# A change to a kernel

A Trainium2 kernel in raw Bass. Each change is traced through the code before it is run; then its result is given, and at the end why.

## The inputs

From the reference program:

~~~python
D_MODEL = 1024
BATCH = 1
SEQ = 512
DEPTH = 1
DEC_BATCH = 8
DEC_SEQ = 8
PAST_LEN = 4096
PAGE_SIZE = 128
D_CONV = D_MODEL // 2
CONV_W = 31
N_HEADS = 4
HEAD_DIM = D_MODEL // N_HEADS
D_MLSTM = N_HEADS * HEAD_DIM
D_FF = -(-8 * D_MODEL // (3 * 256)) * 256
CHUNK = 64
EPS = 1e-6
D_IN = 2 * D_CONV + 4 * D_MLSTM + 2 * N_HEADS + 2 * D_MODEL
kernel_name = "hybrid_conformer_mlstm_decode_step"
_drawn_inputs = setup_inputs
def setup_inputs(seed: int = 0) -> dict:
    key = jax.random.key(seed)
    ks = jax.random.split(key, 24)
    f32 = jnp.float32
    nrm = lambda k, shape, s: jax.random.normal(k, shape, f32) * s
    f_off = 2 * D_CONV + 4 * D_MLSTM + N_HEADS
    b_in = nrm(ks[5], (DEPTH, D_IN), 0.02)
    b_in = b_in.at[:, f_off:f_off + N_HEADS].add(3.0)
    return {
        "x_prompt": nrm(ks[0], (BATCH, SEQ, D_MODEL), 1.0),
        "x_sample": nrm(ks[1], (DEC_BATCH, DEC_SEQ, D_MODEL), 1.0),
        "cache_conv": nrm(ks[2], (DEPTH, DEC_BATCH, CONV_W - 1, D_CONV), 0.5),
        "state_mlstm_C": nrm(ks[3], (DEPTH, DEC_BATCH, N_HEADS, HEAD_DIM, HEAD_DIM), 0.05),
        "state_mlstm_n": nrm(ks[4], (DEPTH, DEC_BATCH, N_HEADS, HEAD_DIM), 0.1),
        "state_mlstm_m": nrm(ks[6], (DEPTH, DEC_BATCH, N_HEADS), 0.5),
        "g_mix_norm": 1.0 + nrm(ks[7], (DEPTH, D_MODEL), 0.02),
        "w_in": nrm(ks[8], (DEPTH, D_MODEL, D_IN), D_MODEL ** -0.5),
        "b_in": b_in,
        "w_dwconv": nrm(ks[9], (DEPTH, CONV_W, D_CONV), CONV_W ** -0.5),
        "b_dwconv": nrm(ks[10], (DEPTH, D_CONV), 0.02),
        "g_conv_norm": 1.0 + nrm(ks[11], (DEPTH, D_CONV), 0.02),
        "b_conv_norm": nrm(ks[12], (DEPTH, D_CONV), 0.02),
        "w_conv_out": nrm(ks[13], (DEPTH, D_CONV, D_MODEL), D_CONV ** -0.5),
        "g_mlstm_norm": 1.0 + nrm(ks[14], (DEPTH, D_MLSTM), 0.02),
        "w_out": nrm(ks[15], (DEPTH, D_MODEL, D_MODEL), D_MODEL ** -0.5),
        "g_ffn_norm": 1.0 + nrm(ks[16], (DEPTH, D_MODEL), 0.02),
        "w_ffn_in": nrm(ks[17], (DEPTH, D_MODEL, 2 * D_FF), D_MODEL ** -0.5),
        "w_ffn_out": nrm(ks[18], (DEPTH, D_FF, D_MODEL), D_FF ** -0.5),
        "g_final": 1.0 + nrm(ks[19], (D_MODEL,), 0.02),
    }
def setup_inputs(seed=0):
    import zlib
    import numpy as np
    out = dict(_drawn_inputs(seed))
    spreads = {}
    factors = {'b_dwconv': 4.055,
     'g_conv_norm': 6.853,
     'b_conv_norm': 8.0,
     'g_mlstm_norm': 8.0,
     'g_ffn_norm': 4.145,
     'g_final': 2.835}
    for name, (base, spread) in spreads.items():
        noise = np.random.default_rng([zlib.crc32(name.encode()), seed]).standard_normal(out[name].shape)
        drawn = base * np.exp(spread * noise) if base else spread * noise
        out[name] = __import__('jax').numpy.asarray(drawn.astype(out[name].dtype))
    for name, factor in factors.items():
        out[name] = (out[name] * factor).astype(out[name].dtype)
    return out
~~~

## The kernel

This version passes the check below. Parts that the changes do not touch are left out, as marked.

~~~python
from contextlib import ExitStack
import numpy as np
import concourse.bass as bass
from concourse import mybir
F32 = mybir.dt.float32
F32R = mybir.dt.float32r
ALU = mybir.AluOpType
ACT = mybir.ActivationFunctionType
P = 128
D = 1024
KT = D // P
TP, TS = 512, 64
T = TP + TS
HALF = T // 2
SB, SL = 8, 8
# ... lines 16 to 20 left out
NB = TP // P
# ... lines 22 to 27 left out
GROUPS = (8, 6, 8)
# ... lines 29 to 41 left out
V_GFFN = V_GMIX + KT
# ... lines 43 to 77 left out
PLAIN = 4
# ... lines 79 to 81 left out
KH = KT // 2
WB = KH * P
LAST_G = len(GROUPS) - 1
# ... lines 85 to 89 left out
ROUNDS, OUT_AT, _q = [], [], 0
# ... lines 91 to 101 left out
SECONDS = [sum(_n // 2 for _n in GROUPS[:_g + 1]) for _g in range(len(GROUPS))]
def is_in(i):
    return 0 <= i < NR and ROUNDS[i][0] == "in"
def is_out(i):
    return 0 <= i < NR and ROUNDS[i][0] == "out"
def place_of(i):
    g, k = tile_of(ROUNDS[i][1])
    kh = GROUPS[g] // 2
    return ("first", g, k) if k < kh else ("second", g, k - kh)
def is_held(i):
    return is_in(i) and i + 1 in OUT_AT and OUT_AT.index(i + 1) < LAST_G
def ins_before(i):
    return sum(is_in(k) for k in range(i))
def outs_before(i):
    return sum(is_out(k) for k in range(i))
def seconds_before(i):
    return sum(is_in(k) and place_of(k)[0] == "second" for k in range(i))
def firsts_before(i):
    return PLAIN + sum(is_in(k) and place_of(k)[0] == "first" for k in range(i))
# ... lines 121 to 125 left out
class Tally:
    def __init__(self, eng, sem):
        self.eng, self.sem, self.n, self.turn = eng, sem, 0, 0
# ... lines 129 to 131 left out
    def settle(self, back=0):
        self.eng.wait_ge(self.sem, self.turn + (self.n - back))
# ... lines 134 to 138 left out
def build(nc, xT, vecs, gate_w, gate_b, cache, w_cgcv, w_head, w_ga, w_co, w_o, w_fi, w_fp, w_fo0, w_fo1, w_fo2,
          st_c, st_n, st_m, y, conv_p, conv_s, cn_p, m_p, c_s, n_s, m_s):
    with ExitStack() as ctx:
# ... lines 142 to 147 left out
        def sem(name):
            return ctx.enter_context(nc.semaphore(name))
# ... lines 150 to 164 left out
        tmp = sb("tmp", [2, T])
# ... lines 166 to 255 left out
        BLK = 2 * KH * HALF
# ... lines 257 to 264 left out
        hid_a, hid_a32 = split_blocks("hid_a", 5, [KH, HALF], pool_base + 4 * 4 * BLK)
        sum2, sum2_32 = split_blocks("sum2", 1, [WB], pool_base + 4 * 9 * BLK)
        assert pool_base + 4 * (9 * BLK + 2 * WB) <= nc.sbuf_usable_end
        hid_b, hid_b32 = split_blocks("hid_b", 2, [KH, HALF], h_base)
# ... lines 269 to 274 left out
        COLS = {"nB11": (cols_a, cols_a32, 0), "B21": (cols_a, cols_a32, 1), "nT2": (cols_a, cols_a32, 2),
# ... lines 276 to 281 left out
        def ccols(name, part):
            t, _, k = COLS[name]
            return t[:, k, part, :, :]
        def csum(name):
            _, t, k = COLS[name]
# ... lines 287 to 393 left out
        plain_product = sem("plain_product_ready")
        chunk_loaded = [sem(f"chunk_loaded{s}") for s in range(2)]
        a11_a12_hi = sem("a11_a12_hi_ready")
        a11_a12_lo = sem("a11_a12_lo_ready")
# ... lines 398 to 401 left out
        s2_hi = sem("s2_hi_ready")
        s2_lo = sem("s2_lo_ready")
        s4_sum = sem("s4_sum_ready")
# ... lines 405 to 410 left out
        p_done = {n: sem(f"product_{n}_done") for n in ("P1", "P2", "P3", "P4", "P5", "P6", "P7")}
        snapped = sem("running_sum_copied")
        mid_read = sem("p5_read")
        set_free = sem("bank_set_read")
        gate_left_ready = sem("pair_gate_left_ready")
        gate_right_ready = sem("pair_gate_right_ready")
        psilu_ready = sem("pair_silu_ready")
        tile_ready = sem("gated_tile_ready")
        first_sum = sem("first_half_tile_sum_ready")
        first_hi = sem("first_half_tile_hi_ready")
        first_lo = sem("first_half_tile_lo_ready")
        held_copied = sem("held_tile_right_copied")
        held_hi = sem("held_tile_left_hi_ready")
        held_lo = sem("held_tile_left_lo_ready")
        second_sum = sem("second_half_tile_sums_ready")
        second_hi = sem("second_half_tile_hi_ready")
# ... lines 427 to 432 stand in the diff
        y_ready = sem("y_ready")
        y_pool_ready = sem("y_pool_ready")
        xfin_ready = sem("x_times_final_gain_ready")
        y_stored = sem("y_stored")
        acc_zero = sem("acc_zero")
# ... lines 438 to 442 left out
        def _(sp):
            for s in (slot_read[0], slot_read[1], act_read, dve_read, gb_used, cp_free):
                sp.sem_inc(s, START)
# ... lines 446 to 490 left out
        def _(pool):
# ... lines 492 to 496 left out
            for k in range(1, KT, 2):
                pool.wait_ge(sq_ready, k + 1)
                if k == 1:
                    pool.tensor_copy(hf[:, 0, :], tmp[:, 1, :]).then_inc(sq_added_odd, 1)
                else:
                    pool.wait_ge(sq_added_odd, k // 2)
                    pool.tensor_tensor(hf[:, 0, :], hf[:, 0, :], tmp[:, 1, :], ALU.add).then_inc(sq_added_odd, 1)
# ... lines 504 to 602 left out
        def _(act):
# ... lines 604 to 684 left out
            with act.Fori(0, NH) as h:
# ... lines 686 to 744 left out
                for k in range(2):
                    use(CP_USE + k)
                    act.activation(cp[:, k, :], bank(CP_USE + k)[:, 0:VE], ACT.Copy).then_inc(act_read, 1)
# ... lines 748 to 763 left out
            for j in range(CT):
# ... lines 765 to 767 left out
                act.activation(tmp[:, j % 2, :], conv[:, j, :], ACT.Square).then_inc(csq_ready, 1)
# ... lines 769 to 772 left out
            for j in range(CT):
# ... lines 774 to 779 left out
                act.activation(c_hi[:, j, :], conv[:, j, :], ACT.Copy).then_inc(chi_ready, 1)
# ... lines 781 to 785 left out
            with act.Fori(0, N_CO // 2) as i:
                for p in range(2):
                    for o in range(2):
                        j = i * 4 + (2 * p + o)
                        act.wait_ge(m_ready, j + 1)
                        act.activation(row(m_hi, j), row(merged, j), ACT.Copy).then_inc(mhi_ready, 1)
                        if o == 0:
                            split_hi(i + (U_CO + 2) // 2, p)
            def squares(i):
                for s in range(2):
                    act.wait_ge(slot_read[s], i + (C_O + 1))
                    act.wait_ge(sq_added, i * 2 + (SQ1 + s - 1))
                    act.activation(tmp[:, s, :], row(x, i * 2 + s), ACT.Square).then_inc(sq_ready, 1)
                    act.activation(row(h_hi, i * 2 + s), row(x, i * 2 + s), ACT.Copy,
                                   scale=vcol(i * 2 + (V_GFFN + s))).then_inc(hhi_ready, 1)
# ... lines 801 to 806 left out
            def plain_silu(p):
                act.wait_ge(slot_read[PLAIN_SLOTS[p][0]], PLAIN_FREE[p][0] + 1)
                act.activation(tmp[:, p % 2, :], tmp[:, p % 2, :], ACT.Silu).then_inc(silu_ready, 1)
            def input_hi(name, sem_, count, src, scale=1.0):
                act.wait_ge(sem_, count)
                act.activation(ccols(name, 0), src, ACT.Copy, scale=scale).then_inc(ccols_hi, 1)
            def hi_a11_a12(i):
                act.wait_ge(chunk_loaded[i % 2], 16 * (i // 2 + 1))
                if i == 0:
                    act.wait_ge(unit_done, U_END - 1)
                else:
                    act.wait_ge(p_done["P2"], i)
                n = half_of(i) * P
                act.activation(main[:, 0:4:2, 0, 0:n], blocks_of(i)[:, 1:4:2, :], ACT.Copy).then_inc(a11_a12_hi, 1)
            def hi_s1_s3(i):
                act.wait_ge(s1_s3_sum, i + 1)
                n = half_of(i) * P
                act.activation(main[:, 1:4:2, 0, 0:n], main_32[:, 1:4:2, 1, 0:n], ACT.Copy).then_inc(s1_s3_hi, 1)
            def hi_s2(i):
                act.wait_ge(s2_sum, i + 1)
                n = half_of(i) * P
                act.activation(sum2[:, 0, 0, 0:n], sum2_32[:, 0, 1, 0:n], ACT.Copy).then_inc(s2_hi, 1)
            def hi_a22_s4(i):
                act.wait_ge(s4_sum, i + 1)
                if i:
                    act.wait_ge(p_done["P3"], i)
                else:
                    act.wait_ge(unit_done, U_END)
                n = half_of(i) * P
                act.activation(late[:, 0:2, 0, 0:n], blocks_of(i)[:, 0:4:3, :], ACT.Copy).then_inc(a22_s4_hi, 1)
            def gate(i, b):
                return hf[:, i % 2, b * HALF:b * HALF + HALF]
            def snap_p1(i):
                act.wait_ge(p_done["P1"], i + 1)
                if i < 2:
                    act.wait_ge(plain_product, PLAIN - 1 + i)
                else:
                    act.wait_ge(set_free, i - 1)
                    if is_out(i - 2):
                        act.wait_ge(x_step, 5 * outs_before(i - 1))
                    else:
                        act.wait_ge(tile_ready, ins_before(i - 1))
                act.activation(gate(i, 0), ps[:, 3 * (i % 2), 0:HALF], ACT.Copy).then_inc(snapped, 1)
            def snap_u2(i):
                act.wait_ge(p_done["P6"], i + 1)
                act.activation(gate(i, 1), ps[:, 3 * (i % 2), 0:HALF], ACT.Copy).then_inc(snapped, 1)
            def snap_u3(i):
                act.wait_ge(p_done["P7"], i + 1)
                act.activation(tmp[:, i % 2, 0:HALF], ps[:, 3 * (i % 2), 0:HALF], ACT.Copy).then_inc(snapped, 1)
            def pair_silu(i):
# ... lines 857 to 862 stand in the diff
            def held_tile_hi(n):
                act.wait_ge(tile_ready, ins_before(OUT_AT[n]))
                act.wait_ge(s1_s3_sum, OUT_AT[n] + KT // 2 + 1)
                act.activation(hid_a32[:, 3, 1, 0, :], acc[:, HALF:T], ACT.Copy).then_inc(held_copied, 1)
                act.activation(hid_a[:, 0, 0, 0, :], acc[:, 0:HALF], ACT.Copy).then_inc(held_hi, 1)
                act.wait_ge(first_sum, FIRSTS[n] + 1)
                act.activation(hid_a[:, 1, 0, 0, :], hid_a32[:, 2, 1, 0, :], ACT.Copy).then_inc(first_hi, 1)
            def second_tile_hi(i):
                _, g, k = place_of(i)
                act.wait_ge(tile_ready, ins_before(i + 1))
                act.activation(hid_b[:, 0:2, 0, k, :], hid_b32[:, 0:2, 1, k, :], ACT.Copy).then_inc(second_hi, 1)
            def second_sums_tile_hi(i):
                _, g, k = place_of(i)
                act.wait_ge(second_sum, 2 * (seconds_before(i) + 1))
                act.activation(hid_a[:, 2:5, 0, k, :], hid_a32[:, 2:5, 1, k, :], ACT.Copy).then_inc(second_sums_hi, 1)
            def row_squares(j, rows_done):
# ... lines 879 to 881 left out
                act.activation(x[:, j, :], x[:, j, :], ACT.Copy, scale=vcol(V_GFIN + j)).then_inc(xfin_ready, 1)
# ... lines 883 to 887 left out
            input_hi("B21", hn_ready, KT, normed(1, 0))
            plain_silu(1)
            input_hi("nB22", hn_ready, KT, normed(1, 1), -1.0)
            plain_hi(5)
            input_hi("nT2", csums_ready, 2, csum("nT2"))
            input_hi("T1", csums_ready, 2, csum("T1"))
            plain_hi(6)
            input_hi("nT3", csums_ready, 3, csum("nT3"))
            plain_silu(2)
            input_hi("nT4", csums_ready, 4, csum("nT4"))
# ... lines 898 to 905 stand in the diff
                    snap_p1(i)
                    hi_s2(i)
                    hi_s1_s3(i)
                else:
                    hi_s1_s3(i)
                    snap_p1(i)
# ... lines 912 to 937 stand in the diff
            snap_u3(NR - 1)
            row_squares(KT - 2, KT)
            row_squares(KT - 1, KT)
            deviation(3, sum_done, 3)
        @block.tensor
        def _(pe):
            def unit(u, s, w, occupied, hi, lo, nkt, ready=None):
                pe.wait_ge(lo_ready, u + 1)
                pe.wait_ge(slot_read[s], occupied)
                for k in range(nkt):
                    if ready is not None:
                        ready(k)
                    for wt, parts in ((w_hi, (hi, lo)), (w_lo, (hi,))):
                        for src in parts:
                            for b in range(2):
                                last = pe.matmul(ps[:, 2 * s + b, 0:HALF], wt[:, w, k * P:k * P + P],
                                                 src[:, k, b * HALF:b * HALF + HALF],
                                                 start=(k == 0 and wt is w_hi and src is hi),
                                                 stop=(k == nkt - 1 and wt is w_lo))
                last.then_inc(unit_done, 1)
            def mean(s, weights, src, done):
# ... lines 959 to 961 left out
                last.then_inc(done, 1)
# ... lines 963 to 1005 left out
            with pe.Fori(0, NH) as h:
# ... lines 1007 to 1029 left out
                for s in range(5):
                    use(S_USE + s)
                    t0, n, rows_ = (s * P, TP - s * P, P) if s < NB else (TP, TS, TS)
# ... lines 1033 to 1147 left out
            with pe.Fori(0, N_CO // 2) as i:
                for p in range(2):
                    pe.wait_ge(lo_ready, i * 2 + (U_CO + p + 1))
                    for o in range(2):
                        s = 2 * p + o
                        pe.wait_ge(slot_read[s], i + (C_CO, C_CO, C2_CO, C3_CO)[s])
                        for k in range(CT):
                            at = (o * CT + k) * P
                            for wt, parts in ((w_hi, (c_hi, c_lo)), (w_lo, (c_hi,))):
                                for src in parts:
                                    for b in range(2):
                                        last = pe.matmul(ps[:, 2 * s + b, 0:HALF], wt[:, p, at:at + P],
                                                         src[:, k, b * HALF:b * HALF + HALF],
                                                         start=(k == 0 and wt is w_hi and src is c_hi),
                                                         stop=(k == CT - 1 and wt is w_lo))
                        last.then_inc(unit_done if o else co_first, 1)
            two_units(U_O, C_O, m_hi, m_lo, KT, mlo_ready, 0)
            def ffn_input(k):
                if k == KT - 1:
                    pe.wait_ge(sq_added, SQ1 + KT)
                    pe.wait_ge(slot_read[0], C_NORM)
                    mean(0, mean_d, acc, sum_done)
                pe.wait_ge(h2lo_ready, k + 1)
# ... lines 1171 to 1181 stand in the diff
                                         stop=(k == kh - 1 and wp == 1), skip_group_check=True)
                last.then_inc(p_done[done], 1)
            def of_input(i, n):
                if i == 0:
                    pe.wait_ge(ccols_lo, n)
# ... lines 1187 to 1192 stand in the diff
                    pe.wait_ge(slot_read[0], C_NORM + 3)
                elif i == 1:
                    pe.wait_ge(slot_read[1], C_NORM + 2)
                    pe.wait_ge(slot_read[2], C2_FF + 2)
                else:
                    pe.wait_ge(set_free, i - 1)
                of_input(i, 1)
                of_tiles(i, first_lo, FIRSTS)
# ... lines 1201 to 1214 stand in the diff
                    pe.wait_ge(slot_read[1], C_NORM + 2)
                of_input(i, 4)
                product(i, "P5", "S1", "T1", 2, True)
            def p7(i):
                pe.wait_ge(snapped, 3 * i + 2)
                of_input(i, 5)
                product(i, "P7", "S3", "nT3", 0, False)
            def p4(i):
# ... lines 1223 to 1240 stand in the diff
                    p2(i)
                    if i:
                        p3(i - 1)
                    p6(i)
                    p5(i)
                p7(i)
            p4(NR - 1)
            p3(NR - 1)
# ... lines 1249 to 1252 left out
        def _(dve):
            steps = Tally(dve, dve_step)
            def split_lo(u, s):
                dve.wait_ge(hi_ready, u + 1)
                dve.tensor_tensor(w_lo[:, s, :], raw[:, s, :], w_hi[:, s, :].bitcast(F32), ALU.subtract)\
                    .then_inc(lo_ready, 1)
            def add_square(k):
                dve.wait_ge(sq_ready, k + 1)
                if k == 0:
                    dve.tensor_copy(acc[:, :], tmp[:, 0, :]).then_inc(sq_added, 1)
                else:
                    dve.wait_ge(sq_added, k // 2)
                    dve.tensor_tensor(acc[:, :], acc[:, :], tmp[:, 0, :], ALU.add).then_inc(sq_added, 1)
# ... lines 1266 to 1269 left out
            for k in range(KT):
                dve.wait_ge(x_loaded[k], 16)
                dve.wait_ge(xghi_ready, k + 1)
                dve.scalar_tensor_tensor(xg_lo[:, k, :], x[:, k, :], vcol(V_GMIX + k), xg_hi[:, k, :].bitcast(F32),
                                         ALU.mult, ALU.subtract).then_inc(xglo_ready, 1)
# ... lines 1275 to 1344 left out
            first = slice(TP, T, SL)
# ... lines 1346 to 1654 left out
            def input_lo(name, n, src, negated=False):
                dve.wait_ge(ccols_hi, n)
                if negated:
                    dve.scalar_tensor_tensor(ccols(name, 1), src, -1.0, ccols(name, 0).bitcast(F32),
                                             ALU.mult, ALU.subtract).then_inc(ccols_lo, 1)
# ... lines 1660 to 1662 left out
            def sums_1_3(i):
                dve.wait_ge(chunk_loaded[i % 2], 16 * (i // 2 + 1))
                if i:
                    dve.wait_ge(p_done["P7"], i)
                else:
                    dve.wait_ge(unit_done, U_END)
                n, r = half_of(i) * P, blocks_of(i)
                dve.tensor_tensor(main_32[:, 1:4:2, 1, 0:n], r[:, 0:2, :],
                                  r[:, 2, :].unsqueeze(1).broadcast_to([P, 2, n]), ALU.add).then_inc(s1_s3_sum, 1)
            def sum_2(i):
                dve.wait_ge(s1_s3_sum, i + 1)
                n = half_of(i) * P
                dve.scalar_tensor_tensor(sum2_32[:, 0, 1, 0:n], main_32[:, 1, 1, 0:n], -1.0, blocks_of(i)[:, 1, :],
                                         ALU.mult, ALU.subtract).then_inc(s2_sum, 1)
            def sum_4(i):
                dve.wait_ge(s2_sum, i + 1)
                dve.wait_ge(a11_a12_lo, i + 1)
                r = blocks_of(i)
                dve.tensor_tensor(r[:, 3, :], r[:, 3, :], sum2_32[:, 0, 1, 0:half_of(i) * P], ALU.subtract)\
                    .then_inc(s4_sum, 1)
            def lo_a11_a12(i):
                dve.wait_ge(a11_a12_hi, i + 1)
                n = half_of(i) * P
                dve.tensor_tensor(main[:, 0:4:2, 1, 0:n], blocks_of(i)[:, 1:4:2, :],
                                  main[:, 0:4:2, 0, 0:n].bitcast(F32), ALU.subtract).then_inc(a11_a12_lo, 1)
            def lo_s2(i):
                dve.wait_ge(s2_hi, i + 1)
                n = half_of(i) * P
                dve.tensor_tensor(sum2[:, 0, 1, 0:n], sum2_32[:, 0, 1, 0:n], sum2[:, 0, 0, 0:n].bitcast(F32),
                                  ALU.subtract).then_inc(s2_lo, 1)
            def lo_s1_s3(i):
                dve.wait_ge(s1_s3_hi, i + 1)
                dve.wait_ge(s2_sum, i + 1)
                n = half_of(i) * P
                dve.tensor_tensor(main[:, 1:4:2, 1, 0:n], main_32[:, 1:4:2, 1, 0:n],
                                  main[:, 1:4:2, 0, 0:n].bitcast(F32), ALU.subtract).then_inc(s1_s3_lo, 1)
            def lo_a22_s4(i):
                dve.wait_ge(a22_s4_hi, i + 1)
                n = half_of(i) * P
                dve.tensor_tensor(late[:, 0:2, 1, 0:n], blocks_of(i)[:, 0:4:3, :], late[:, 0:2, 0, 0:n].bitcast(F32),
                                  ALU.subtract).then_inc(a22_s4_lo, 1)
            def gate(i, b):
                return hf[:, i % 2, b * HALF:b * HALF + HALF]
            def bank_of(i, k):
                return ps[:, 3 * (i % 2) + k, 0:HALF]
            def up_right(i):
                up = tmp[:, i % 2, 0:HALF]
                dve.wait_ge(snapped, 3 * i + 3)
                dve.tensor_tensor(up, bank_of(i, 2), up, ALU.add).then_inc(mid_read, 1)
            def gate_left(i):
                dve.wait_ge(snapped, 3 * i + 1)
                dve.wait_ge(p_done["P2"], i + 1)
                dve.tensor_tensor(gate(i, 0), gate(i, 0), bank_of(i, 1), ALU.subtract).then_inc(gate_left_ready, 1)
            def gate_right(i):
                dve.wait_ge(p_done["P3"], i + 1)
                dve.tensor_tensor(gate(i, 1), bank_of(i, 2), gate(i, 1), ALU.add).then_inc(gate_right_ready, 1)
            def gated_tile(i):
                where, g, k = place_of(i)
                if is_held(i):
                    left, right = acc[:, 0:HALF], acc[:, HALF:T]
                elif where == "first":
                    left, right = hid_a32[:, 0, 1, k, :], hid_a32[:, 3, 1, k, :]
                else:
                    left, right = hid_b32[:, 0, 1, k, :], hid_b32[:, 1, 1, k, :]
                dve.wait_ge(psilu_ready, ins_before(i + 1))
                dve.wait_ge(mid_read, i + 1)
                if where == "first":
                    dve.scalar_tensor_tensor(left, bank_of(i, 0), -1.0, gate(i, 0), ALU.mult, ALU.mult)\
                        .then_inc(set_free, 1)
                    dve.tensor_tensor(right, tmp[:, i % 2, 0:HALF], gate(i, 1), ALU.mult).then_inc(tile_ready, 1)
                else:
                    dve.tensor_tensor(left, bank_of(i, 0), gate(i, 0), ALU.mult).then_inc(set_free, 1)
                    dve.scalar_tensor_tensor(right, tmp[:, i % 2, 0:HALF], -1.0, gate(i, 1), ALU.mult, ALU.mult)\
                        .then_inc(tile_ready, 1)
            def first_tile_sum(k):
                dve.tensor_tensor(hid_a32[:, 2, 1, k, :], hid_a32[:, 3, 1, k, :], hid_a32[:, 0, 1, k, :], ALU.add)\
                    .then_inc(first_sum, 1)
            def first_tile_lo(n, k):
                dve.wait_ge(first_hi, n + 1)
                dve.tensor_tensor(hid_a[:, 0:2, 1, k, :], hid_a32[:, 0:3:2, 1, k, :],
                                  hid_a[:, 0:2, 0, k, :].bitcast(F32), ALU.subtract).then_inc(first_lo, 1)
            def held_tile_sum(n):
                dve.wait_ge(s1_s3_sum, OUT_AT[n] + KT // 2 + 1)
                dve.wait_ge(tile_ready, ins_before(OUT_AT[n]))
                dve.wait_ge(set_free, OUT_AT[n])
                dve.tensor_tensor(hid_a32[:, 2, 1, 0, :], acc[:, HALF:T], acc[:, 0:HALF], ALU.add).then_inc(first_sum, 1)
            def held_tile_lo(n):
                dve.wait_ge(held_hi, n + 1)
                dve.tensor_tensor(hid_a[:, 0, 1, 0, :], acc[:, 0:HALF], hid_a[:, 0, 0, 0, :].bitcast(F32), ALU.subtract)\
                    .then_inc(held_lo, 1)
                dve.wait_ge(first_hi, FIRSTS[n] + 1)
                dve.tensor_tensor(hid_a[:, 1, 1, 0, :], hid_a32[:, 2, 1, 0, :], hid_a[:, 1, 0, 0, :].bitcast(F32),
                                  ALU.subtract).then_inc(first_lo, 1)
            def second_tile_sums(i):
                _, g, k = place_of(i)
                dve.wait_ge(tile_ready, ins_before(i + 1))
                dve.wait_ge(set_free, i + 1)
                dve.wait_ge(first_sum, (FIRSTS[g - 1] if g else 0) + k + 1)
                dve.wait_ge(held_copied, g)
                dve.tensor_tensor(hid_a32[:, 2:4, 1, k, :], hid_a32[:, 2:4, 1, k, :],
# ... lines 1763 to 1769 stand in the diff
                dve.wait_ge(second_hi, seconds_before(i) + 1)
# ... lines 1771 to 1776 stand in the diff
                dve.tensor_tensor(hid_a[:, 2:5, 1, k, :], hid_a32[:, 2:5, 1, k, :],
                                  hid_a[:, 2:5, 0, k, :].bitcast(F32), ALU.subtract).then_inc(second_sums_lo, 1)
            def x_half(i, r, b):
                return x[:, 2 * ROUNDS[i][2] + r, b * HALF:b * HALF + HALF]
            def x_wait(i, n):
                dve.wait_ge(x_step, 5 * outs_before(i) + n)
            def x_of_p2(i):
                dve.wait_ge(p_done["P2"], i + 1)
                x_half_ = x_half(i, 0, 0)
                dve.tensor_tensor(x_half_, x_half_, bank_of(i, 1), ALU.add).then_inc(x_p2, 1)
            def x_of_u3(i):
                dve.wait_ge(snapped, 3 * i + 3)
                dve.tensor_tensor(x_half(i, 1, 1), x_half(i, 1, 1), tmp[:, i % 2, 0:HALF], ALU.add).then_inc(x_step, 1)
            def x_of_p5(i):
                x_wait(i, 1)
                dve.wait_ge(p_done["P5"], i + 1)
                dve.tensor_tensor(x_half(i, 1, 1), x_half(i, 1, 1), bank_of(i, 2), ALU.add).then_inc(mid_read, 1)
            def x_of_p4(i):
                dve.wait_ge(p_done["P4"], i + 1)
                dve.tensor_tensor(x_half(i, 1, 0), x_half(i, 1, 0), bank_of(i, 0), ALU.add).then_inc(x_step, 1)
            def x_of_p1_u2(i):
# ... lines 1798 to 1800 left out
                dve.tensor_tensor(row_, row_, hf[:, i % 2, :], ALU.subtract).then_inc(x_step, 1)
            def x_of_p3(i):
                x_wait(i, 3)
                dve.wait_ge(p_done["P3"], i + 1)
                dve.tensor_tensor(x_half(i, 0, 1), x_half(i, 0, 1), bank_of(i, 2), ALU.subtract).then_inc(x_step, 1)
                x_wait(i, 4)
                dve.wait_ge(mid_read, i + 1)
                dve.sem_inc(set_free, 1)
                dve.sem_inc(x_step, 1)
                if ROUNDS[i][1] == LAST_G:
                    dve.sem_inc(x_row, 2)
# ... lines 1812 to 1827 left out
            input_sum(1, "T1", normed(0, 1), normed(0, 0), ALU.subtract)
            input_lo("B21", 2, normed(1, 0))
            input_sum(2, "nT2", csum("T1"), normed(1, 1), ALU.subtract)
# ... lines 1831 to 1833 left out
            input_sum(3, "nT3", normed(0, 1), normed(1, 1), ALU.subtract)
            input_sum(4, "nT4", normed(1, 0), csum("nT2"), ALU.add)
            plain_lo(6)
            plain_gate(2)
            input_lo("nT2", 4, csum("nT2"))
            input_lo("T1", 5, csum("T1"))
            plain_up(2)
            plain_lo(7)
            plain_scale(2)
            input_lo("nT3", 6, csum("nT3"))
# ... lines 1844 to 1860 stand in the diff
                if i - 4 in OUT_AT[:LAST_G]:
                    held_tile_sum(OUT_AT.index(i - 4))
# ... lines 1863 to 1870 stand in the diff
                    plain_up(3)
# ... lines 1872 to 1917 stand in the diff
                    dve.memset(acc[:, :], 0.0).then_inc(acc_zero, 1)
                    dve.wait_ge(acc_zero, 2)
                if i > OUT_AT[LAST_G]:
                    add_row_square(2 * (i - 1 - OUT_AT[LAST_G]))
                    add_row_square(2 * (i - 1 - OUT_AT[LAST_G]) + 1)
# ... lines 1923 to 1930 left out
            for b in range(2):
                half = rs[:, b * HALF:(b + 1) * HALF]
# ... lines 1933 to 2013 left out
~~~

## The check

Each version is built for the chip and then run in the instruction-level simulator with its race detector on. The run must end, and the outputs must be finite and agree with the reference within bounds. A version can fail by a data race, a semaphore race, a deadlock, NaN or inf, wrong values, a read of memory that it has not written, or a refusal by the build. The simulator fills memory that was never written with NaN and refuses most reads of bytes that still belong to an earlier tile.

## Change 1, to the kernel above

~~~diff
--- before.py
+++ after.py
@@ -427,6 +427,15 @@
         second_lo = sem("second_half_tile_lo_ready")
         second_sums_hi = sem("second_half_tile_sums_hi_ready")
         second_sums_lo = sem("second_half_tile_sums_lo_ready")
+        end_left_silu = sem("last_tile_left_silu_ready")
+        end_right_silu = sem("last_tile_right_silu_ready")
+        end_left = sem("last_tile_left_ready")
+        end_left_hi = sem("last_tile_left_hi_ready")
+        end_left_lo = sem("last_tile_left_lo_ready")
+        end_sums_hi = sem("last_tile_nt2_nt3_hi_ready")
+        end_sums_lo = sem("last_tile_nt2_nt3_lo_ready")
+        end_rest_hi = sem("last_tile_nt4_right_hi_ready")
+        end_rest_lo = sem("last_tile_nt4_right_lo_ready")
         x_step = sem("x_step")
         x_p2 = sem("x_p2_added")
         x_row = sem("x_rows_ready")
@@ -857,6 +866,26 @@
                 act.wait_ge(gate_left_ready, ins_before(i + 1))
                 act.wait_ge(gate_right_ready, ins_before(i + 1))
                 act.activation(hf[:, i % 2, :], hf[:, i % 2, :], ACT.Silu, scale=-1.0).then_inc(psilu_ready, 1)
+            def end_left_silu_of(i):
+                act.wait_ge(gate_left_ready, ins_before(i + 1))
+                act.activation(gate(i, 0), gate(i, 0), ACT.Silu, scale=-1.0).then_inc(end_left_silu, 1)
+            def end_right_silu_of(i):
+                act.wait_ge(gate_right_ready, ins_before(i + 1))
+                act.activation(gate(i, 1), gate(i, 1), ACT.Silu, scale=-1.0).then_inc(end_right_silu, 1)
+            def end_tile_left_hi(i):
+                _, g, k = place_of(i)
+                act.wait_ge(end_left, 1)
+                act.activation(hid_b[:, 0, 0, k, :], gate(i, 0), ACT.Copy).then_inc(end_left_hi, 1)
+            def end_sums_tile_hi(i):
+                _, g, k = place_of(i)
+                act.wait_ge(second_sum, 2 * seconds_before(i) + 1)
+                act.activation(hid_a[:, 2:4, 0, k, :], hid_a32[:, 2:4, 1, k, :], ACT.Copy).then_inc(end_sums_hi, 1)
+            def end_rest_tile_hi(i):
+                _, g, k = place_of(i)
+                act.wait_ge(second_sum, 2 * seconds_before(i) + 2)
+                act.activation(hid_a[:, 4, 0, k, :], hid_a32[:, 4, 1, k, :], ACT.Copy).then_inc(end_rest_hi, 1)
+                act.wait_ge(tile_ready, ins_before(i + 1))
+                act.activation(hid_b[:, 1, 0, k, :], hid_b32[:, 1, 1, k, :], ACT.Copy).then_inc(end_rest_hi, 1)
             def first_tile_hi(n, k):
                 act.wait_ge(first_sum, n + 1)
                 act.activation(hid_a[:, 0:2, 0, k, :], hid_a32[:, 0:3:2, 1, k, :], ACT.Copy).then_inc(first_hi, 1)
@@ -898,8 +927,25 @@
             plain_hi(7)
             hi_a11_a12(0)
             plain_silu(3)
+            for k in range(PLAIN - 1):
+                first_tile_hi(k, k)
+            def last_turn(i):
+                snap_u3(i - 1)
+                hi_s1_s3(i)
+                snap_p1(i)
+                end_left_silu_of(i - 1)
+                hi_s2(i)
+                end_tile_left_hi(i - 1)
+                end_right_silu_of(i - 1)
+                end_sums_tile_hi(i - 1)
+                hi_a11_a12(i + 1)
+                snap_u2(i)
+                end_rest_tile_hi(i - 1)
+                hi_a22_s4(i)
             for i in range(NR):
-                last_turn = i == OUT_AT[LAST_G]
+                if i == OUT_AT[LAST_G]:
+                    last_turn(i)
+                    continue
                 if i:
                     snap_u3(i - 1)
                 if i == 0:
@@ -912,26 +958,19 @@
                     hi_s2(i)
                 if i - 4 in OUT_AT[:LAST_G]:
                     held_tile_hi(OUT_AT.index(i - 4))
-                if last_turn:
-                    pair_silu(i - 1)
-                    second_tile_hi(i - 1)
-                    second_sums_tile_hi(i - 1)
-                    hi_a22_s4(i)
                 if i + 1 < NR:
                     hi_a11_a12(i + 1)
-                if not last_turn:
-                    hi_a22_s4(i)
-                if is_in(i - 1) and not last_turn:
+                hi_a22_s4(i)
+                if i == 0:
+                    first_tile_hi(PLAIN - 1, PLAIN - 1)
+                snap_u2(i)
+                if is_in(i - 1):
                     pair_silu(i - 1)
-                snap_u2(i)
-                if is_in(i - 1) and place_of(i - 1)[0] == "second" and not last_turn:
-                    second_tile_hi(i - 1)
-                if is_in(i - 1) and place_of(i - 1)[0] == "second" and not last_turn:
-                    second_sums_tile_hi(i - 1)
-                elif is_in(i - 1) and not is_held(i - 1) and not last_turn:
-                    first_tile_hi(firsts_before(i - 1), place_of(i - 1)[2])
-                if i < PLAIN:
-                    first_tile_hi(i, i)
+                    if place_of(i - 1)[0] == "second":
+                        second_tile_hi(i - 1)
+                        second_sums_tile_hi(i - 1)
+                    elif not is_held(i - 1):
+                        first_tile_hi(firsts_before(i - 1), place_of(i - 1)[2])
                 if i > OUT_AT[LAST_G]:
                     row_squares(2 * (i - 1 - OUT_AT[LAST_G]), 2 * (i - 1 - OUT_AT[LAST_G]) + 2)
                     row_squares(2 * (i - 1 - OUT_AT[LAST_G]) + 1, 2 * (i - 1 - OUT_AT[LAST_G]) + 2)
@@ -1171,11 +1210,13 @@
             for j in range(2 * PLAIN):
                 unit(U_FF + j, PLAIN_SLOTS[j // 2][j % 2], j % 2, PLAIN_FREE[j // 2][j % 2], h_hi, h_lo, KT,
                      ready=ffn_input if j == 0 else None)
-            def product(i, done, rows_, cols_, bank_, first):
+            def product(i, done, rows_, cols_, bank_, first, last_tile=None):
                 at = 3 * (i % 2) + bank_
                 of = ccols if is_in(i) else chid
                 kh = half_of(i)
                 for k in range(kh):
+                    if last_tile is not None and k == kh - 1:
+                        pe.wait_ge(last_tile, 1)
                     for wp, cp_ in ((0, 0), (0, 1), (1, 0)):
                         last = pe.matmul(ps[:, at, 0:HALF], wrows(rows_, wp)[:, k * P:k * P + P], of(cols_, cp_)[:, k, :],
                                          start=(first and k == 0 and wp == 0 and cp_ == 0),
@@ -1187,6 +1228,13 @@
             def of_tiles(i, sem_, counts):
                 if i in OUT_AT:
                     pe.wait_ge(sem_, counts[OUT_AT.index(i)])
+            def of_second(i, sem_):
+                if i == OUT_AT[LAST_G]:
+                    pe.wait_ge(sem_, SECONDS[LAST_G] - 1)
+                elif i in OUT_AT:
+                    pe.wait_ge(sem_, SECONDS[OUT_AT.index(i)])
+            def of_last(i, sem_):
+                return sem_ if i == OUT_AT[LAST_G] else None
             def p1(i):
                 pe.wait_ge(a11_a12_lo, i + 1)
                 if i == 0:
@@ -1201,14 +1249,14 @@
                 product(i, "P1", "A11", "nB11", 0, True)
             def p2(i):
                 of_input(i, 2)
-                of_tiles(i, second_lo, SECONDS)
-                product(i, "P2", "A12", "B21", 1, True)
+                of_second(i, second_lo)
+                product(i, "P2", "A12", "B21", 1, True, of_last(i, end_left_lo))
             def p6(i):
                 pe.wait_ge(s2_lo, i + 1)
                 pe.wait_ge(snapped, 3 * i + 1)
                 of_input(i, 3)
-                of_tiles(i, second_sums_lo, SECONDS)
-                product(i, "P6", "nS2", "nT2", 0, False)
+                of_second(i, second_sums_lo)
+                product(i, "P6", "nS2", "nT2", 0, False, of_last(i, end_sums_lo))
             def p5(i):
                 pe.wait_ge(s1_s3_lo, i + 1)
                 if i == 0:
@@ -1223,18 +1271,18 @@
                 pe.wait_ge(a22_s4_lo, i + 1)
                 pe.wait_ge(snapped, 3 * i + 3)
                 of_input(i, 6)
-                product(i, "P4", "A22", "nT4", 0, False)
+                product(i, "P4", "A22", "nT4", 0, False, of_last(i, end_rest_lo))
             def p3(i):
                 pe.wait_ge(mid_read, i + 1)
                 of_input(i, 7)
-                product(i, "P3", "S4", "nB22", 2, False)
+                product(i, "P3", "S4", "nB22", 2, False, of_last(i, end_rest_lo))
             for i in range(NR):
                 p1(i)
                 if i:
                     p4(i - 1)
                 if i == OUT_AT[LAST_G]:
+                    p3(i - 1)
                     p5(i)
-                    p3(i - 1)
                     p2(i)
                     p6(i)
                 else:
@@ -1763,7 +1811,8 @@
                                   hid_b32[:, 1, 1, k, :].unsqueeze(1).broadcast_to([P, 2, HALF]), ALU.add)\
                     .then_inc(second_sum, 1)
                 dve.wait_ge(second_sum, 2 * seconds_before(i) + 1)
-                dve.tensor_tensor(hid_a32[:, 4, 1, k, :], hid_b32[:, 0, 1, k, :], hid_a32[:, 2, 1, k, :], ALU.add)\
+                left = gate(i, 0) if i + 1 == OUT_AT[LAST_G] else hid_b32[:, 0, 1, k, :]
+                dve.tensor_tensor(hid_a32[:, 4, 1, k, :], left, hid_a32[:, 2, 1, k, :], ALU.add)\
                     .then_inc(second_sum, 1)
             def second_tile_lo(i):
                 _, g, k = place_of(i)
@@ -1771,6 +1820,37 @@
                 dve.wait_ge(second_sum, 2 * seconds_before(i) + 2)
                 dve.tensor_tensor(hid_b[:, 0:2, 1, k, :], hid_b32[:, 0:2, 1, k, :], hid_b[:, 0:2, 0, k, :].bitcast(F32),
                                   ALU.subtract).then_inc(second_lo, 1)
+            def end_tile_left(i):
+                _, g, k = place_of(i)
+                dve.wait_ge(end_left_silu, 1)
+                dve.wait_ge(p_done["P4"], i + 1)
+                dve.tensor_tensor(gate(i, 0), bank_of(i, 0), gate(i, 0), ALU.mult).then_inc(end_left, 1)
+            def end_tile_left_lo(i):
+                _, g, k = place_of(i)
+                dve.wait_ge(end_left_hi, 1)
+                dve.tensor_tensor(hid_b[:, 0, 1, k, :], gate(i, 0), hid_b[:, 0, 0, k, :].bitcast(F32),
+                                  ALU.subtract).then_inc(end_left_lo, 1)
+            def end_tile_right(i):
+                _, g, k = place_of(i)
+                dve.wait_ge(end_right_silu, 1)
+                dve.wait_ge(mid_read, i + 1)
+                dve.wait_ge(end_left, 1)
+                dve.sem_inc(set_free, 1)
+                dve.scalar_tensor_tensor(hid_b32[:, 1, 1, k, :], tmp[:, i % 2, 0:HALF], -1.0, gate(i, 1),
+                                         ALU.mult, ALU.mult).then_inc(tile_ready, 1)
+            def end_sums_tile_lo(i):
+                _, g, k = place_of(i)
+                dve.wait_ge(end_sums_hi, 1)
+                dve.wait_ge(second_sum, 2 * seconds_before(i) + 2)
+                dve.tensor_tensor(hid_a[:, 2:4, 1, k, :], hid_a32[:, 2:4, 1, k, :],
+                                  hid_a[:, 2:4, 0, k, :].bitcast(F32), ALU.subtract).then_inc(end_sums_lo, 1)
+            def end_rest_tile_lo(i):
+                _, g, k = place_of(i)
+                dve.wait_ge(end_rest_hi, 2)
+                dve.tensor_tensor(hid_a[:, 4, 1, k, :], hid_a32[:, 4, 1, k, :], hid_a[:, 4, 0, k, :].bitcast(F32),
+                                  ALU.subtract)
+                dve.tensor_tensor(hid_b[:, 1, 1, k, :], hid_b32[:, 1, 1, k, :], hid_b[:, 1, 0, k, :].bitcast(F32),
+                                  ALU.subtract).then_inc(end_rest_lo, 1)
             def second_sums_tile_lo(i):
                 _, g, k = place_of(i)
                 dve.wait_ge(second_sums_hi, seconds_before(i) + 1)
@@ -1844,17 +1924,40 @@
             input_lo("nT4", 7, csum("nT4"))
             input_lo("nB22", 7, normed(1, 1), True)
             plain_gate(3)
+            dve.wait_ge(plain_product, PLAIN - 1)
+            steps.settle()
+            for k in range(PLAIN - 1):
+                first_tile_sum(k)
             lo_a11_a12(0)
+            for k in range(PLAIN - 1):
+                first_tile_lo(k, k)
+            def last_turn(i):
+                sums_1_3(i)
+                up_right(i - 1)
+                sum_2(i)
+                lo_s1_s3(i)
+                end_tile_left(i - 1)
+                gate_right(i - 1)
+                end_tile_left_lo(i - 1)
+                end_tile_right(i - 1)
+                second_tile_sums(i - 1)
+                lo_s2(i)
+                end_sums_tile_lo(i - 1)
+                sum_4(i)
+                x_of_p2(i)
+                lo_a11_a12(i + 1)
+                end_rest_tile_lo(i - 1)
+                lo_a22_s4(i)
             for i in range(NR):
-                last_turn = i == OUT_AT[LAST_G]
+                if i == OUT_AT[LAST_G]:
+                    last_turn(i)
+                    continue
                 sums_1_3(i)
                 if is_in(i - 1):
                     up_right(i - 1)
                 elif is_out(i - 1):
                     x_of_u3(i - 1)
                 sum_2(i)
-                if last_turn:
-                    lo_s1_s3(i)
                 sum_4(i)
                 if is_out(i - 1):
                     x_of_p5(i - 1)
@@ -1863,8 +1966,7 @@
                 lo_s2(i)
                 if is_out(i - 1):
                     x_of_p4(i - 1)
-                if not last_turn:
-                    lo_s1_s3(i)
+                lo_s1_s3(i)
                 if is_out(i - 1):
                     x_of_p1_u2(i - 1)
                 if i == 0:
@@ -1872,46 +1974,34 @@
                     plain_scale(3)
                     dve.wait_ge(plain_product, PLAIN)
                     steps.settle()
-                if last_turn:
-                    gate_right(i - 1)
-                    gated_tile(i - 1)
-                    second_tile_sums(i - 1)
-                    second_tile_lo(i - 1)
-                    second_sums_tile_lo(i - 1)
-                    lo_a22_s4(i)
-                    x_of_p2(i)
-                elif is_in(i):
+                    first_tile_sum(PLAIN - 1)
+                if is_in(i):
                     gate_left(i)
                 else:
                     x_of_p2(i)
-                if i < PLAIN:
-                    first_tile_sum(i)
                 if i + 1 < NR:
                     lo_a11_a12(i + 1)
                 if i - 4 in OUT_AT[:LAST_G]:
                     held_tile_lo(OUT_AT.index(i - 4))
-                if is_in(i - 1) and not last_turn:
+                if is_in(i - 1):
                     gate_right(i - 1)
                     lo_a22_s4(i)
                     gated_tile(i - 1)
                     if place_of(i - 1)[0] == "second":
                         second_tile_sums(i - 1)
                         second_tile_lo(i - 1)
+                        second_sums_tile_lo(i - 1)
                     elif not is_held(i - 1):
                         dve.wait_ge(tile_ready, ins_before(i))
                         dve.wait_ge(set_free, i)
                         first_tile_sum(place_of(i - 1)[2])
+                        first_tile_lo(firsts_before(i - 1), place_of(i - 1)[2])
                 elif is_out(i - 1):
                     x_of_p3(i - 1)
                     lo_a22_s4(i)
-                elif i == 0:
+                else:
                     lo_a22_s4(i)
-                if is_in(i - 1) and place_of(i - 1)[0] == "second" and not last_turn:
-                    second_sums_tile_lo(i - 1)
-                elif is_in(i - 1) and not is_held(i - 1) and not last_turn:
-                    first_tile_lo(firsts_before(i - 1), place_of(i - 1)[2])
-                if i < PLAIN:
-                    first_tile_lo(i, i)
+                    first_tile_lo(PLAIN - 1, PLAIN - 1)
                 if i == OUT_AT[LAST_G - 1] + KT // 2:
                     dve.wait_ge(held_lo, LAST_G)
                     dve.wait_ge(held_copied, LAST_G)
~~~

### Trace

1. Diff walk.
- Nine new semaphores: `end_left_silu` through `end_rest_lo`.
- ACT helpers split the pair silu and the hi copies of the last tile. They touch `hf`, `hid_b`, `hid_b32`, `hid_a` and `hid_a32`.
- ACT loop: three `first_tile_hi` calls move ahead of the loop, `last_turn(i)` becomes its own sequence, and `snap_u2` moves ahead of `pair_silu`.
- PE: `product` gains `last_tile`, `of_second` and `of_last` are added, and in round `OUT_AT[LAST_G]` the call `p3(i - 1)` precedes `p5(i)`.
- DVE helpers: `second_tile_sums` takes `left` from `gate(i, 0)` for the last tile, and six `end_*` functions are added.
- DVE loop: three first sums and first los move ahead of the loop, and there is a separate `last_turn(i)`.

2. Round numbers. `GROUPS = (8, 6, 8)` with `PLAIN = 4` leaves 18 input rounds, and there are 12 output rounds. With one held tile ahead of each of the first two output runs, `OUT_AT = [5, 15, 26]`, `NR = 30` and `SECONDS = [4, 7, 11]`. The `ROUNDS` builder is left out, but these counts fit `is_held` and `place_of`. Round 25 is then the last second-half tile, k = 3, in bank set 3..5. Round 26 uses banks 0..2.

3. Do the early first tiles wait in a cycle? DVE passes `plain_gate(3)`, waits `plain_product` 3, settles, then makes sums 0..2. ACT passes `plain_silu(3)`, which needs only earlier DVE work, then `first_tile_hi(0..2)` on `first_sum` 1..3. DVE `lo_a11_a12(0)` needs `a11_a12_hi` 1, issued on ACT before `plain_silu(3)`, and `first_tile_lo` needs `first_hi` 1..3. The chain advances. What previously occupied those `hid_a` bytes is in omitted lines, so that aliasing cannot be decided here.

4. Round 0. `first_tile_sum(3)` follows `plain_product` 4 and a settle. ACT's `first_tile_hi(3)` waits `first_sum` 4, and DVE's `first_tile_lo(3, 3)` waits `first_hi` 4. `second_tile_sums(0)`, in round 1, rewrites `hid_a32[:, 2:4, 1, 0, :]` after `first_tile_lo(0, 0)`, which itself waited for the ACT read.

5. Middle round, i = 10. Can `snap_u2(10)` ahead of `pair_silu(9)` clash? It writes `hf[:, 0, 288:576]`, while the silu works on `hf[:, 1, :]`. It waits P6(10), which needs `s2_lo` 11 and `snapped` 31; neither depends on that silu. No cycle.

6. PE in round 26: p1(26), p4(25), p3(25), p5(26), p2(26), p6(26). p3(25) needs `mid_read` 26, from `up_right(25)`, the second DVE call. p5(26) needs `s1_s3_lo` 27, the fourth. p2 needs `second_lo` 10, plus `end_left_lo` 1 before k = 3. p6 needs `s2_lo` 27 and `end_sums_lo`. All are reachable.

7. ACT against DVE in round 26, for deadlock. `end_left_silu_of(25)` waits `gate_left_ready` 18, met in round 25. DVE `end_tile_left` waits on it and on P4 26. `gate_right` waits P3 26. ACT then makes `end_left_hi` and, after `gate_right_ready` 18, `end_right_silu`. DVE makes `end_left_lo`, the right half, and sums 21 and 22. ACT `end_sums_hi` waits 2*10+1 = 21. `hi_a11_a12(27)` waits P2 27, `snap_u2(26)` waits P6 27, and `end_rest_tile_hi` waits `second_sum` 22 and `tile_ready` 18. No cycle is seen.

8. Is bank set 3..5 released too early by `dve.sem_inc(set_free, 1)`? Bank 3 was read by the instruction behind `end_left`, waited for directly. Bank 4's reader is covered by `gate_left_ready`, then `end_left_silu`. Bank 5's readers are covered by `mid_read` 26 and by `gate_right_ready` through `end_right_silu`. `set_free` becomes 26, which p1(27) needs.

9. Can `snap_p1(27)` overwrite `hf[:, 1, 0:288]` while `left = gate(i, 0)` is still needed? ACT first passes `end_rest_tile_hi`, whose `second_sum` 22 marks that sum's completion. It also passes `hi_a11_a12(27)`, behind P2 and thus `end_left_lo`. Every reader is finished.

10. Sources of S4 in round 26. DVE order is now `sum_2`, `lo_s1_s3`, the left and right tile work, `second_tile_sums`, `lo_s2(i)`, `end_sums_tile_lo`, `sum_4(i)`. Before, `sum_4` stood ahead of `lo_s2`, as it still does in every other round. Does `lo_s2` destroy what `sum_4` reads? `lo_s2` writes `sum2[:, 0, 1, 0:n]` from `sum2_32[:, 0, 1, 0:n]`; `sum_4` reads `sum2_32[:, 0, 1, ...]`. Both names come from one `split_blocks("sum2", 1, [WB], ...)` call, and the assertion reserves only `2 * WB` words for both parts together. The two are views of the same bytes: part 1 holds the full sum until `lo_s2` replaces it by the low residue. `sum_4(26)` therefore subtracts the residue of S2 instead of S2. S4 is wrong, and P3 puts that into two row tiles of x.

11. Is that new read-after-write ordered? `sum_4(26)` waits `s2_sum` 27, raised by `sum_2`, and `a11_a12_lo` 27, raised in round 25. The write in `lo_s2(26)` raises `s2_lo`, which only PE's p6 waits for. The intervening `end_sums_tile_lo` waits `end_sums_hi` and `second_sum` 22, both stemming from instructions before `lo_s2`. Nothing makes DVE observe completion of `lo_s2`. The Trainium skill's VectorE page says same-engine program order and DRAIN do not make a read-after-write safe; it measured that one intervening op hides the staleness, which is not a declared order. The printed DVE code waits on its own semaphore for such reads, for instance `second_sum` inside `second_tile_sums` and `acc_zero` after the memset.

12. Remaining places. `end_rest_tile_lo` leaves its first subtraction without an increment; PE waits only on the second one's `end_rest_lo`. Whether the detector accepts that depends on in-order completion on DVE; the skill calls the queue strict FIFO. `end_sums_tile_lo` waits `second_sum` 22 before overwriting block 2 in place, so the nT4 sum reads the full value. The signs of both halves match `gated_tile`. The new operands are SBUF or a single PSUM input, legal for these engines.

13. Weighing. The certain fault is `sum_4` placed behind `lo_s2` in round 26. It is an unordered read of bytes just written by `lo_s2`, and even when ordered it yields a wrong S4. With the race detector on, the unordered access should be met during the run, before outputs are compared. If the detector treats DVE as ordered, wrong values follow instead. Forecast: a data race on `sum2`, with wrong values as the alternative.

Verdict before the run: it fails with a data race (chance of passing: 4 in 100).

### Result

The version failed with a data race.

~~~text
RaceCondition: Single-core race (core 0)
READ(sum2_32_139) without proper synchronization with prior op WRITE(sum2_138) which is DVE instruction #1154, but this READ is only synchronized with DVE instructions through #1153.
Prior Instruction I-9771 : DVE TensorTensor wait:S[s2_hi_ready]>=27 out=[dt.float32r@sum2_138_set+512:[[1024, 128], [1, 512]]] in=[dt.float32@sum2_32_139_set+512:[[1024, 128], [1, 512]], dt.float32@sum2_138_set:[[1024, 128], [1, 512]]] op=AluOpType.subtract  update:S[s2_lo_ready]++1
Current Instruction I-9777 : DVE TensorTensor wait:S[a11_a12_lo_ready]>=27 out=[dt.float32@raw0_145_set+1536:[[2048, 128], [1, 512]]] in=[dt.float32@raw0_145_set+1536:[[2048, 128], [1, 512]], dt.float32@sum2_32_139_set+512:[[1024, 128], [1, 512]]] op=AluOpType.subtract  update:S[s4_sum_ready]++1
~~~

## Trying a fix

Steps 10 and 11 found it: I-9771, `lo_s2(26)` (`s2_hi_ready` 27), is the prior write #1154; I-9777, `sum_4(26)` (`a11_a12_lo_ready` 27), reads the same bytes, ordered through #1153. The repair must put the full-sum read first; another wait would only order a wrong value.

~~~diff
--- before.py
+++ after.py
@@ -1942,7 +1942,7 @@
                 end_tile_right(i - 1)
                 second_tile_sums(i - 1)
+                sum_4(i)
                 lo_s2(i)
                 end_sums_tile_lo(i - 1)
-                sum_4(i)
                 x_of_p2(i)
                 lo_a11_a12(i + 1)
~~~

`sum_4(26)` now reads the full S2 behind its wait on `s2_sum` 27, and `lo_s2` replaces it afterwards, as in every other round. Its `a11_a12_lo` 27 dates from round 25, so no cycle arises. The remaining risk is a hidden fault in the code after this point, such as the first subtraction of `end_rest_tile_lo`, which has no increment; the increment of the next DVE instruction should cover it. A pass is likely. Chance of passing: 87 in 100.

The patched version passed the check.

The pass confirms that the order of `sum_4(i)` and `lo_s2(i)` was the fault and that no second one lay behind it in the simulator; the patched version was not run on a chip. It cures the fault, since the full S2 is read before it is replaced. Given up is the place of `lo_s2(i)` ahead of `sum_4(i)`. Directly behind `lo_s1_s3(i)` would be another place for `sum_4(i)`.

## Why change 1 failed

The deciding rule is the detector's: a read on the same engine needs the writer's completion observed. The Trainium skill's VectorE page agrees for a read-after-write. Before the change, `sum_4(i)` ahead of `lo_s2(i)` protected these lines.

A chip would be harmed (not run): the page measured that one intervening DVE op, here that of `end_sums_tile_lo`, removes staleness, so `sum_4` would subtract the residue.

The trace in hindsight. The forecast was right. Steps 10 and 11 decided it.

Step 1 miscounts: the diff adds five `end_*` functions on DVE, not six, which does not touch the verdict. One side claim in step 10 is also false: "P3 puts that into two row tiles of x". `x_of_p3` subtracts bank 2 only from `x_half(i, 0, 1)`, the right half of one row tile.

The recounted numbers hold: `OUT_AT` 5, 15, 26, `SECONDS` 4, 7, 11, `second_sum` 21 and 22, `set_free` 26.

The patched version settles two doubts as far as the check goes: step 12's first subtraction without an increment and step 3's left-out `hid_a` aliasing, since it keeps both. Step 2 rested on the left-out `ROUNDS` builder.

To carry over. When a same-engine sequence is reordered around an in-place split, list every reader of the full value through each aliased view. Check that each comes before the residue overwrites it, and that any read after that write is ordered behind the writer's completion, by a wait on its semaphore or on an increment that itself comes after that completion, or by an explicit drain between the two.
